# A change to a kernel

A Trainium2 kernel in Tile. Each change is traced through the code before it is run; then its result is given, and at the end why.

## The inputs

From the reference program:

~~~python
D_MODEL = 1024
BATCH = 1
SEQ = 2048
DEPTH = 1
N_Q_HEADS = 16
N_KV_HEADS = 2
HEAD_DIM = 64
Q_GROUP = N_Q_HEADS // N_KV_HEADS
ATTN_WIDTH = N_Q_HEADS * HEAD_DIM
KV_WIDTH = N_KV_HEADS * HEAD_DIM
WINDOW = 128
BLOCK = 128
NEG_INF = -1e30
NUM_BUCKETS = 32
MAX_DISTANCE = 128
POOL_WINDOWS = (2, 4, 8, 16)
N_POOL_GROUPS = 4
POOL_WIDTH = D_MODEL
POOL_GROUP_WIDTH = POOL_WIDTH // N_POOL_GROUPS
DEEPNORM_ALPHA = (2 * DEPTH) ** 0.25
DEEPNORM_BETA = (8 * DEPTH) ** -0.25
LN_EPS = 1e-5
SPLITS = (ATTN_WIDTH, KV_WIDTH, KV_WIDTH, ATTN_WIDTH, POOL_WIDTH, POOL_WIDTH, D_MODEL, D_MODEL)
IN_WIDTH = sum(SPLITS)
kernel_name = "hybrid_swa_sink_pool_deepnorm_adaln"
_drawn_inputs = setup_inputs
def setup_inputs(seed: int = 0) -> dict:
    key = jax.random.key(seed)
    ks = jax.random.split(key, 16)
    f32 = jnp.float32
    n = lambda k, shape: jax.random.normal(k, shape, f32)
    return {
        "x": n(ks[0], (BATCH, SEQ, D_MODEL)),
        "c": n(ks[1], (BATCH, D_MODEL)),
        "rel_bias": 0.5 * n(ks[2], (NUM_BUCKETS, N_Q_HEADS)),
        "w_ada": 0.1 * D_MODEL ** -0.5 * n(ks[3], (DEPTH, D_MODEL, 3 * D_MODEL)),
        "b_ada": 0.01 * n(ks[4], (DEPTH, 3 * D_MODEL)),
        "w_in": D_MODEL ** -0.5 * n(ks[5], (DEPTH, D_MODEL, IN_WIDTH)),
        "sinks": n(ks[6], (DEPTH, N_Q_HEADS)),
        "w_pool_mix": POOL_GROUP_WIDTH ** -0.5 * n(ks[7], (DEPTH, N_POOL_GROUPS, POOL_GROUP_WIDTH, POOL_GROUP_WIDTH)),
        "pool_scale": 1.0 + 0.1 * n(ks[8], (DEPTH, POOL_WIDTH)),
        "w_attn_proj": DEEPNORM_BETA * ATTN_WIDTH ** -0.5 * n(ks[9], (DEPTH, ATTN_WIDTH, D_MODEL)),
        "w_pool_proj": DEEPNORM_BETA * POOL_WIDTH ** -0.5 * n(ks[10], (DEPTH, POOL_WIDTH, D_MODEL)),
        "w_out": DEEPNORM_BETA * D_MODEL ** -0.5 * n(ks[11], (DEPTH, D_MODEL, D_MODEL)),
        "ln_gain": 1.0 + 0.02 * n(ks[12], (DEPTH, D_MODEL)),
        "ln_bias": 0.02 * n(ks[13], (DEPTH, D_MODEL)),
    }
def setup_inputs(seed=0):
    import zlib
    import numpy as np
    out = dict(_drawn_inputs(seed))
    spreads = {}
    factors = {'c': 4.439,
     'rel_bias': 8.0,
     'w_ada': 4.447,
     'b_ada': 8.0,
     'sinks': 8.0,
     'pool_scale': 7.063,
     'w_attn_proj': 3.191,
     'ln_gain': 2.89,
     'ln_bias': 2.747}
    for name, (base, spread) in spreads.items():
        noise = np.random.default_rng([zlib.crc32(name.encode()), seed]).standard_normal(out[name].shape)
        drawn = base * np.exp(spread * noise) if base else spread * noise
        out[name] = __import__('jax').numpy.asarray(drawn.astype(out[name].dtype))
    for name, factor in factors.items():
        out[name] = (out[name] * factor).astype(out[name].dtype)
    return out
~~~

## The kernel

This version passes the check below. Parts that the changes do not touch are left out, as marked.

~~~python
import math
from contextlib import ExitStack
import numpy as np
import concourse.bass as bass
import concourse.tile as tile
from concourse import mybir
from concourse.masks import make_identity
from concourse._compat import with_exitstack
F32 = mybir.dt.float32
F32R = mybir.dt.float32r
AF = mybir.ActivationFunctionType
ALU = mybir.AluOpType
PSUM = bass.MemoryType.PSUM
DRAM = bass.MemoryType.DRAM
P = 128
D = 1024
S = 2048
KT = D // P
CH = 512
NCH = S // CH
NB = CH // P
HEADS = 16
HD = 64
# ... lines 24 to 47 left out
def kernel_body(
# ... lines 49 to 55 left out
    wadat: bass.AP,
    wada: bass.AP,
# ... lines 58 to 61 left out
    mix: bass.AP,
    pscale: bass.AP,
    wap: bass.AP,
    wpp: bass.AP,
    wout: bass.AP,
    gain: bass.AP,
    lnb: bass.AP,
    out: bass.AP,
):
    nc = tc.nc
    pe, act, dve, pool, sp = (Ordered(tc, e) for e in (nc.tensor, nc.scalar, nc.vector, nc.gpsimd, nc.sync))
    dp = ctx.enter_context(tc.tile_pool(name="dp", bufs=1, space=DRAM))
    cp = ctx.enter_context(tc.tile_pool(name="cp", bufs=1))
    ps = ctx.enter_context(tc.tile_pool(name="ps", bufs=1, space=PSUM))
# ... lines 76 to 82 stand in the diff
    psc = cp.tile([P, KT], F32, name="psc")
    carry = cp.tile([P, KT, 16], F32, name="carry")
    fix = cp.tile([P, 4, 16], F32, name="fix")
    mhalf = cp.tile([P, 1], F32, name="mhalf")
    warm = cp.tile([P, 1], F32, name="warm")
    wmix_d = dp.tile([KT, P, 2, KT, P], F32, name="wmix_d")
    e_d = dp.tile([HEADS, ET], F32, name="e_d")
    e_rep = dp.tile([P, HEADS, ET], F32, name="e_rep")
    gate_d = dp.tile([KT, P], F32, name="gate_d")
    set_names = ("B11", "T1", "T2", "B21", "T3", "B22", "T4", "B12")
    def set_store(name):
        return {n: dp.tile([2, P, 2, CH], F32, name=f"{name}_{n}") for n in set_names}
    def split_store(name):
        return {n: dp.tile([4, P, 2, CH], F32, name=f"{name}_{n}_split") for n in set_names}
    b12_d = dp.tile([2, P, 2, CH], F32, name="b12_d")
# ... lines 98 to 102 left out
    gates_d = {n: dp.tile([2, KT, 2, P, CH], F32, name=f"{n}_d") for n in ("ag", "pg", "ma", "mp")}
    y_d = dp.tile([S // P, P, KT, P], F32, name="y_d")
    def as32(ap):
        return ap.bitcast(F32)
    def low(engine, dst, src, hi):
        engine.tensor_tensor(dst, src, as32(hi), ALU.subtract)
    def mm(*args, **kw):
        pe.matmul(*args, **kw)
    def mm3(acc, whi, wlo, uhi, ulo, start, stop, **kw):
        mm(acc, whi, uhi, start=start, stop=False, **kw)
        mm(acc, whi, ulo, start=False, stop=False, **kw)
        mm(acc, wlo, uhi, start=False, stop=stop, **kw)
    def bank(tag="mm"):
        return ps.tile([P, CH], F32, tag=tag, bufs={"mm": 4, "lg": 2, "pt": 1, "pv": 1}[tag], name=tag)
    class Pools:
        def __init__(self, name, **bufs):
            self.name, self.bufs = name, bufs
        def __enter__(self):
            self.stack = ExitStack()
            self.t = self.stack.enter_context(tc.tile_pool(name=self.name, bufs=1, reuse_waits="tile"))
# ... lines 123 to 125 left out
        def weights(self):
            return wp.tile([P, 3, CH], F32, tag="W", bufs=2, name="W")
        def last(self, own):
            return (self.t if own else wp).tile([P, CH], F32, tag="A22", bufs=2, name="A22")
        def split(self):
            return wp.tile([P, D], F32R, tag="wset", bufs=4, name="w_set")
        def spare(self, dt=F32):
            return self.t.tile([P, D], dt, tag="spare", bufs=self.bufs["spare"], name="spare")
        def c(self, name="c", dt=F32, tag="c"):
            return self.t.tile([P, CH], dt, tag=tag, bufs=self.bufs[tag], name=name)
        def p(self, name):
            return self.c(name, tag="p")
    def split_set(name, i, src, n=1, eng=None):
        a, d = eng or (nc.scalar, nc.vector)
        t = sets[name]
        dst = t[:, i : i + n]
        hi, lo = dst[:, :, 0, :], dst[:, :, 1, :]
# ... lines 143 to 146 left out
    def build(ph, name, half, src):
        r = ph.spare()
        nc.sync.dma_start(r, src[half].rearrange("p a b -> p (a b)"))
        split_set(name, 2 * half, r.rearrange("p (a b) -> p a b", a=2), 2)
    def fill_set(name, half, src, eng=None):
        dst = as32(sets[name][:, 2 * half : 2 * half + 2])
        (eng or nc.sync).dma_start(dst, src[2 * half : 2 * half + 2].rearrange("i p h c -> p i h c"))
    def put(store, name, i, src):
        sp.dma_start(store[name][i // 2, :, i % 2, :], src)
    def kept_parts(ph, dst, src):
# ... lines 157 to 161 left out
        def keep():
            for h in range(2):
                sp.dma_start(dst[:, h, :], as32(t[h]))
        return split, keep
    def sums_to(ph, store, i, load, work, b12):
# ... lines 167 to 169 left out
        def fetch():
            b.extend((ph.spare(), ph.spare()))
            for r in range(2):
                load(b[r], r)
        def sub(out, a, c):
            return lambda: pool.tensor_tensor(x(*out), x(*a), x(*c), ALU.subtract)
        todo = [(0, fetch), (3, lambda: work(b[0], 0)), (3.5, lambda: work(b[1], 1))]
        todo += [(at, sub(*z)) for at, z in (
# ... lines 178 to 182 left out
        for at, name, z in (
            (4, "B11", (0, 0)), (4.7, "B12", (0, 1)), (5.4, "B21", (1, 0)), (6.1, "B22", (1, 1)),
            (8.5, "T1", (0, 1)), (10, "T2", (1, 1)), (11.5, "T4", (1, 0)), (13, "T3", (0, 0)),
        ):
            if b12 or name != "B12":
                split, keep = kept_parts(ph, store[name][i], lambda z=z: x(*z))
                todo += [(at, split), (at + 1, keep)]
        return sorted(todo, key=lambda t: t[0])
    def resplit(ph, name, half):
        r = []
        def fetch():
            r.append(ph.spare())
            sp.dma_start(r[0], ain_d[0][name][half].rearrange("p a b -> p (a b)"))
        todo = [(0, fetch)]
        for j in range(2):
            split, keep = kept_parts(ph, ain0_d[name][2 * half + j], lambda j=j: r[0][:, j * CH : (j + 1) * CH])
            todo += [(3 + j, split), (4 + j, keep)]
        return todo
    class Quad:
        def __init__(self, srcs, consume):
            self.srcs, self.consume = srcs, consume
        def load(self, ph, own, q=nc.sync, e=nc.gpsimd):
            self.w, self.a22 = ph.weights(), ph.last(own)
            x = self.w
# ... lines 207 to 221 stand in the diff
            return self.w[:, 0:2]
        def third(self):
            return self.w[:, 0:3:2]
    def halves(hi, lo):
        return [(hi[:, x * CH : (x + 1) * CH], lo[:, x * CH : (x + 1) * CH]) for x in range(2)]
    def by_two(t):
        return t.rearrange("p (a c) -> p a c", a=2)
    def pair_split(ph, raw, a=nc.scalar, d=nc.vector):
        hi, lo = ph.split(), ph.split()
        a.copy(by_two(hi), raw)
        low(d, by_two(lo), raw, by_two(hi))
        return halves(hi, lo)
    def half_split(ph, raw):
        s = ph.split()
# ... lines 236 to 239 left out
    def product(acc, w, name, first=False, i0=0, i1=4):
        t = sets[name]
        hi, lo = w
        for i in range(i0, i1):
            cols = slice(i * P, (i + 1) * P)
            mm3(
                acc,
                hi[:, cols],
                lo[:, cols],
                t[:, i, 0, :],
                t[:, i, 1, :],
                first and i == 0,
# ... lines 252 to 254 left out
    def front(ph, q, tick):
        w = pair_split(ph, q.first())
        q.mid()
        a, b = bank(), bank()
        product(a, w[0], "B11", True)
        tick()
        product(b, w[1], "T1", True)
        tick()
        return a, b, None, None
    def back(ph, grp, opened, nxt, own, tick):
        st = []
        for q, (a, b, c, w) in zip(grp, opened):
# ... lines 267 to 269 left out
            if w is None:
                w = pair_split(ph, q.second())
                q.late()
            if c is None:
                c = bank("lg")
                product(c, w[1], "T2", True)
            tick()
            nc.vector.tensor_tensor(u2, c, u2, ALU.add)
            nc.gpsimd.tensor_tensor(p5, p5, u2, ALU.add)
            product(a, w[0], "B21")
            tick()
            q.consume(ph, 0, 0, a)
            st.append((q, b, c, u2, p5))
        for x, (q, b, c, u2, p5) in enumerate(st):
            w = pair_split(ph, q.third())
            if x < len(nxt):
                nxt[x].load(ph, own)
            product(c, w[1], "T3", True)
            tick()
            nc.vector.tensor_tensor(p5, c, p5, ALU.add)
            q.consume(ph, 1, 1, p5)
            product(b, w[0], "B22")
            tick()
            c12 = ph.c("c12")
            nc.vector.tensor_tensor(c12, b, u2, ALU.add)
            q.consume(ph, 0, 1, c12)
        for q in nxt[len(st) :]:
            q.load(ph, own)
        for q, b, c, u2, p5 in st:
            w = half_split(ph, q.a22)
            product(c, w, "T4")
            tick()
            nc.vector.tensor_tensor(u2, c, u2, ALU.add)
            q.consume(ph, 1, 0, u2)
    now, due = [0], []
    def defer(ticks, f):
        due.append((now[0] + ticks, len(due), f))
# ... lines 307 to 311 left out
    def ring(ph, groups, opened, hooks, nxt, after):
        pos = [0, 0]
        def tick():
            for f in hooks.get((pos[0], pos[1]), ()):
                f()
            for f in hooks.get((pos[0] - len(groups), pos[1]), ()):
# ... lines 318 to 321 left out
        for gi, grp in enumerate(groups):
            pos[:] = [gi, 0]
            own = gi % 2 == 0 and gi + 1 < len(groups)
            back(ph, grp, opened, (groups + [nxt])[gi + 1], own, tick)
            if gi + 1 < len(groups):
                opened = [front(ph, q, tick) for q in groups[gi + 1]]
# ... lines 328 to 331 left out
    def steps(hooks, groups, start, todo):
        sizes = [5 * len(g) + 2 * len(n) for g, n in zip(groups, groups[1:] + [[]])]
        for offset, f in todo:
            gi, at = 0, int(start + offset)
            while at >= sizes[gi]:
                at -= sizes[gi]
                gi += 1
            hooks.setdefault((gi, at), []).append(f)
    PLAN = (
        (0, "B11", 0), (1, "B11", 1), (2, "T1", 0), (4, "T1", 1), (5, "T2", 0), (6, "T2", 1), (8, "B21", 0),
        (9, "B21", 1), (11, "T3", 0), (12, "T3", 1), (14, "B22", 0), (15, "B22", 1), (17, "T4", 0), (18, "T4", 1),
# ... lines 343 to 348 left out
    def planned(hooks, ph, store, last):
        for p, name, half in PLAN:
            if (p < 14) != last:
                continue
            key = (-1, p) if last else (0, p - 14)
            hooks.setdefault(key, []).append(lambda name=name, half=half: set_half(ph, name, half, store))
        return hooks
    def kv_quad(s):
        vts = []
        def consume(ph, mi, t, src):
            if mi == 0:
                take_k(s, t, src)
            else:
                vt = ph.c("vt")
                nc.scalar.copy(vt, src)
                vts.append((t, vt))
        def turn(i):
            if s > 0 and i == 0:
                nc.vector.tensor_copy(vv[:, 0], vv[:, 2 * NB])
            turn_v(*vts[i])
        return Quad((win[TK], win[TV]), consume), turn
    def gate_quad(s, name, base, m, kind):
        def consume(ph, mi, t, src):
            g = ph.c("sig")
            nc.scalar.activation(g, src, AF.Sigmoid)
            if kind == "silu":
                nc.vector.tensor_tensor(g, g, src, ALU.mult)
            elif kind == "scaled":
                nc.vector.scalar_tensor_tensor(g, src, psc[:, m + mi : m + mi + 1], g, ALU.mult, ALU.mult)
            defer(2, lambda: sp.dma_start(gates_d[name][s, m + mi, t], g))
        return Quad((win[base + m], win[base + m + 1]), consume)
    def wide(ph, i):
        return ph.t.tile([P, D], F32, tag=f"wide{i}", bufs=1, name=f"wide{i}")
    def attn_quad(s, m):
        def consume(ph, mi, t, src):
# ... lines 384 to 388 left out
            nc.vector.tensor_tensor(ta[k][:, t * CH : (t + 1) * CH], src, g, ALU.mult)
        return Quad((wap[m], wap[m + 1]), consume)
    def pool_quad(s, m):
        def consume(ph, mi, t, src):
            g = ph.c("gp")
            nc.sync.dma_start(g, gates_d["mp"][s, m + mi, t])
            nc.vector.tensor_tensor(g, src, g, ALU.mult)
            dst = ta[m + mi][:, t * CH : (t + 1) * CH]
            nc.gpsimd.tensor_tensor(dst, g, dst, ALU.add)
            k = 8 * s + 4 * t
            nc.gpsimd.dma_start(
                y_d[k : k + 4, :, m + mi, :].rearrange("s p q -> p s q"), dst.rearrange("p (s q) -> p s q", s=4)
# ... lines 401 to 403 left out
    def load_z(ph, row):
        if row < S // P:
            zs[row] = [wide(ph, 2 + row % 6), 0]
            sp.dma_start(zs[row][0], xr[row * P : (row + 1) * P, :])
    def norm_row(ph, row, z):
        def small(name):
            return ph.t.tile([P, 1], F32, tag=name, bufs=2, name=name)
        total, mean, down, rs = (small(x) for x in ("total", "mean", "down", "rs"))
        def sums():
            act.activation(z, z, AF.Copy, accum_out=total)
        def squares():
            dve.tensor_scalar(mean, total, 1.0 / D, None, ALU.mult)
            dve.tensor_scalar(down, total, -1.0 / D, None, ALU.mult)
            act.activation(ph.spare(), z, AF.Square, bias=down, accum_out=rs)
        def power():
            dve.tensor_scalar(rs, rs, 1.0 / D, EPS, ALU.mult, ALU.add)
            pool.tensor_tensor(rs, rs, mhalf, ALU.pow)
            dve.scalar_tensor_tensor(z, z, mean, vec["gain"], ALU.subtract, ALU.mult)
        def scale():
            dve.scalar_tensor_tensor(z, z, rs, vec["lnb"], ALU.mult, ALU.add)
        def store():
            sp.dma_start(out[row * P : (row + 1) * P, :], z)
            defer(3, lambda: load_z(ph, row + 6))
        for at, f in ((1, sums), (2, squares), (3, power), (4, scale), (5, store)):
# ... lines 428 to 437 left out
    def turn_v(t, vt):
# ... lines 439 to 441 left out
        dst = vv[:, 1 + NB * t : 1 + NB * (t + 1)]
# ... lines 443 to 445 left out
    def take_k(s, t, kp):
# ... lines 447 to 449 left out
        for kv in range(2):
            src = kp[kv * HD : kv * HD + HD, :]
            for half in (kv, 1 - kv):
                dst = kk[half * HD : half * HD + HD, kv, :, c0 : c0 + CH]
# ... lines 454 to 474 left out
    def projection(us):
        acc = bank()
        def part(w, k0, k1):
            hi, lo = w
            for k in range(k0, k1):
                u = us[k // 4][:, k % 4]
                cols = slice(k * P, (k + 1) * P)
# ... lines 482 to 496 left out
    def attention(ph, s, q0, nxt):
# ... lines 498 to 546 left out
        def pool_diff(m, cur, acc):
            pl = cur[:, 16:]
# ... lines 549 to 554 left out
        def finish(kind, store, m, t, src, gate):
# ... lines 556 to 569 left out
            b11, t1, b21 = kept[kind, 0, 0], kept[kind, 0, 1], kept[kind, 1, 0]
# ... lines 571 to 573 left out
            later(store, "T4", i, b21)
            pool.tensor_tensor(b11, t1, b11, ALU.subtract)
            later(store, "T3", i, b11)
        def score_mms(j, b, q, qs):
            k0 = P if s == 0 and b == 0 else 0
            lg = bank("lg").rearrange("p (h k) -> p h k", h=2)
            for h in range(2):
                for hl in range(2):
                    mm(
                        lg[:, h, k0:],
                        qs[:, h, q * P : (q + 1) * P],
                        kk[:, j // 4, hl, b * P + k0 : (b + 2) * P],
# ... lines 586 to 588 left out
            return lg, k0
        def turn_mms(L, k0):
            pt = ps.tile([P, 2, 2, P], F32, tag="pt", bufs=1, name="pt")
            for hf in range(k0 // P, 2):
                for h in range(2):
                    pe.transpose(pt[:, hf, h, :], L[:, h, hf * P : (hf + 1) * P], ident)
            return pt
        def value_mms(j, b, k0, pth, ptl):
            pv = bank("pv")[:, 0 : 2 * P].rearrange("p (h q) -> p h q", h=2)
            todo = [(hf, x) for hf in range(k0 // P, 2) for x in (pth, ptl)]
            for n, (hf, x) in enumerate(todo):
                mm(pv, vv[:, b + hf, j // 4, :], x[:, hf], start=n == 0, stop=n == len(todo) - 1)
            return pv
        slots = []
        for j in range(KT):
            slots += [("mix", j, 0), ("mix", j, 1)]
            if j + 1 < KT:
                slots += [("q", j + 1, 0), ("q", j + 1, 1)]
        N = KT * 2 * NB
        U = 2 * NB
        def stage(kind, half, t):
            return tp.tile([P, CH], F32, tag=f"{kind}{half}{t}", bufs=1, name=f"{kind}{half}{t}")
# ... lines 611 to 613 left out
        tiles = {0: fetch(*slots[0][:2])}
        parts, accs, sums = {}, {}, {}
        lgs, exps, Ls, pvs, outs, ags, pgs = {}, {}, {}, {}, {}, {}, {}
        opened = []
# ... lines 618 to 620 left out
        def early_hi(x, which):
            hi, lo = ph.split(), ph.split()
            pre[x, which] = hi, lo
            act.copy(by_two(hi), nxt_group[x].first())
        def early_lo(x, which):
            hi, lo = pre[x, which]
            low(dve, by_two(lo), nxt_group[x].first(), by_two(hi))
            if which:
                nxt_group[x].late()
        def pair(x, which):
            return halves(*pre[x, which])
        def fill_one(n):
            x = (n - 60) // 2 if n < 64 else (n - 64) // 2
            if n < 64:
                if n % 2 == 0:
                    opened.append([bank(), bank(), None, None])
                k = (n - 60) % 3 == 0
                product(opened[x][k], pair(x, 0)[k], "T1" if k else "B11", True)
            elif n % 2 == 0 and x < 2:
                opened[x][2:] = [bank("lg"), pair(x, 1)]
                product(opened[x][2], pair(x, 1)[1], "T2", True)
        for n in range(N + 5):
            j, t, b = n // U, n // NB % 2, n % NB
            if n < N:
                lgs[n] = score_mms(j, n % U, b, qs[j, t])
            pt = None
            if n - 2 in Ls:
                L, k0 = Ls.pop(n - 2)
                pt = turn_mms(L, k0)
# ... lines 650 to 652 left out
            if n - 3 in pvs:
                pv = pvs.pop(n - 3)
                jj, tt, bb = (n - 3) // U, (n - 3) // NB % 2, (n - 3) % NB
                if bb == 0:
                    outs[jj, tt] = tp.tile([P, CH], F32, tag="o", bufs=2, name="o")
                if bb == 1:
                    ags[jj, tt] = ld("ag", gates_d["ag"][s, jj, tt])
                o2 = tp.tile([HD, 2, P], F32, tag="o2", bufs=2, name="o2")
                act.copy(o2, pv[HD:])
                for h in range(2):
                    dve.tensor_tensor(
                        outs[jj, tt][h * HD : (h + 1) * HD, bb * P : (bb + 1) * P], pv[0:HD, h, :], o2[:, h, :], ALU.add
# ... lines 665 to 668 left out
            if pt is not None:
                h0 = k0 // P
                pth = tp.tile([P, 2, 2, P], F32R, tag="pth", bufs=2, name="pth")
                ptl = tp.tile([P, 2, 2, P], F32R, tag="ptl", bufs=2, name="ptl")
                act.copy(pth[:, h0:], pt[:, h0:])
            if n < N:
                lg, c0 = lgs.pop(n)
                L = tp.tile([P, 2, 260], F32, tag="L", bufs=3, name="L")
                nm = tp.tile([P, 2], F32, tag="nm", bufs=4, name="nm")
                sm = tp.tile([P, 2], F32, tag="sm", bufs=4, name="sm")
                act.copy(L[:, :, 256], nsink[:, 2 * j : 2 * j + 2])
                for h in range(2):
                    dve.tensor_tensor_reduce(
                        L[:, h, c0:256],
                        lg[:, h, c0:],
# ... lines 684 to 686 left out
                        ALU.add,
# ... lines 688 to 699 left out
            if pt is not None:
                low(dve, ptl[:, h0:], pt[:, h0:], pth[:, h0:])
            if n - 1 in exps:
                E, e0, sm = exps.pop(n - 1)
                dve.tensor_scalar(E[:, 1, e0:256], E[:, 1, e0:256], sm[:, 1:2], None, ALU.mult)
                Ls[n - 1] = (E, e0)
            i = n // 2
            if i < len(slots):
                kind, m, st = slots[i]
                if n % 2 == 0:
                    accs[kind, m, st], parts[i] = projection(us[st])
                parts[i](tiles[i // 2][1:], 4 * (n % 2), 4 * (n % 2) + 4)
            elif n >= 60:
                fill_one(n)
            if pt is not None:
# ... lines 715 to 718 left out
            if w in tiles and tiles[w][0] is not None:
# ... lines 720 to 724 left out
            if n % U == 2 and j + 1 < KT:
                bts[j + 1] = bias_tile(j + 1)
            for st in range(2):
                if n % U == 6 + 2 * st - (U if st else 0) and (m := j + 1 - st) < KT and ("q", m, st) in accs:
# ... lines 729 to 732 left out
            for at, x, which in ((57, 0, 0), (60, 1, 0), (62, 0, 1), (64, 1, 1)):
                if n == at:
                    early_hi(x, which)
                if n == at + 1:
                    early_lo(x, which)
            if n in (59, 62):
                nxt_group[n // 62].mid()
            for st in range(2):
                if n % U == 3 + 2 * st and (j, st) in sums:
                    pgs[j, st] = ld("pg", gates_d["pg"][s, j, st])
                if n % U == ((4, 6 + (j + 1 < KT))[st]) and (j, st) in sums:
                    pl = pool_diff(j, sums.pop((j, st)), accs.pop(("mix", j, st)))
                    finish("p", pin_d[s], j, st, pl, pgs.pop((j, st)))
            for st in range(2):
                if n % U == 2 + 2 * st and ("mix", j, st) in accs:
                    sums[j, st] = pool_sums(j, st, accs["mix", j, st])
            for x in [x for x in outs if n == x[0] * U + x[1] * NB + NB + 2]:
                finish("a", ain_d[s], *x, outs.pop(x), ags.pop(x))
            if n in (26, 42):
                fill_set("T1", n // 42, nxt_store["T1"], sp)
            for start, name in ((57, "B11"), (58, "B21"), (59, "T2"), (61, "B22")):
                if n == start:
                    for half in range(2):
                        fill_set(name, half, nxt_store[name], sp)
            if n == 51:
                for q in nxt_group:
                    q.load(ph, False)
        for what in puts:
            put(*what)
        return opened
    make_identity(nc, ident)
    nc.vector.memset(mhalf, -0.5)
    nc.vector.memset(carry, 0.0)
    for g, w in enumerate(POOL_W):
        nc.vector.memset(fix[:, g, :], 1.0)
        for i in range(w - 1):
            nc.vector.memset(fix[:, g, i : i + 1], w / (i + 1.0))
    nc.scalar.activation(warm, mhalf, AF.Sigmoid)
    def fold_parts(ph, g):
        m, r, w = [], [], []
        def fetch(half):
            if half == 0:
                r.append(ph.c("mr"))
                sp.dma_start(r[0], mix[g])
            r.append(ph.spare())
            sp.dma_start(r[-1], wpt[g, half])
# ... lines 779 to 785 stand in the diff
            act.copy(w[0], r[-1])
            low(dve, w[1], r[-1], w[0])
        def fold(half):
            mhi, mlo = m
            hi, lo = w
            for i in range(0, 4, 2):
                acc = bank("pt" if i else "pv").rearrange("p (e c) -> p e c", e=2)
                for e in range(2):
                    for ct in range(2):
                        a0 = ct * CH + (i + e) * P
                        cols = slice(ct * 256, (ct + 1) * 256)
                        mm3(acc[:, e], hi[:, a0 : a0 + P], lo[:, a0 : a0 + P], mhi[:, cols], mlo[:, cols], ct == 0, ct == 1)
                src = acc.rearrange("p e (m d) -> p e m d", m=2)
                st = [ph.c(n, F32R).rearrange("p (m e d) -> p m e d", m=2, e=2) for n in ("st_hi", "st_lo")]
                by = [x.rearrange("p m e d -> p e m d") for x in st]
                nc.scalar.copy(by[0], src)
                low(nc.vector, by[1], src, by[0])
                k = 4 * half + i
                for hl in range(2):
                    dst = wmix_d[2 * g : 2 * g + 2, :, hl, k : k + 2, :].rearrange("m p k d -> p m k d")
                    nc.gpsimd.dma_start(dst, as32(st[hl]))
        return (
            (0, lambda: fetch(0)),
            (1, lambda: split(0)),
            (2, lambda: (fold(0), fetch(1))),
            (3, lambda: split(1)),
            (4, lambda: fold(1)),
        )
    def modulate(u, k):
        dve.tensor_scalar(u, u, mod[:, 8 + k : 9 + k], mod[:, k : k + 1], ALU.mult, ALU.add)
    def gate_quads(s):
        kv, turn = kv_quad(s)
        quads = [kv]
        for name, base, kind in (("ag", TAG, "silu"), ("pg", TPG, "scaled"), ("ma", TMA, ""), ("mp", TMP, "")):
            for m in range(0, KT, 2):
                quads.append(gate_quad(s, name, base, m, kind))
        groups = [quads[i : i + 2] for i in range(0, 14, 2)] + [quads[14:15], quads[15:17]]
        return groups, turn
    def cols(t, n):
        return t[:, n * CH : (n + 1) * CH]
    def gate_modulation(ph, m, cb):
        wa = []
        def fetch():
            wa.append(ph.spare())
            sp.dma_start(wa[0], wada[m])
        def work():
            dve.tensor_tensor_reduce(
# ... lines 833 to 846 stand in the diff
        act.dma_start(psc, pscale)
        act.dma_start(nsink, sinks.partition_broadcast(P))
        act.activation(sg, ct, AF.Sigmoid)
# ... lines 850 to 970 stand in the diff
            at(3 + j // 2, 3 + 5 * (j % 2), lambda j=j: spread_bias(j))
        for i in range(4):
            ks = (i, 4 + i)
            todo = sums_to(
                ph,
                u1_d,
                i,
                lambda x, r, ks=ks: sp.dma_start(x, xt[1, ks[r]]),
# ... lines 979 to 988 stand in the diff
        return ring(ph, groups, opened, hooks, [], lambda tick: first_q(ph, tick))
    def second_phase(ph, opened, groups, turn):
        hooks = {(1, 1 + 2 * i): [lambda i=i: turn(i)] for i in range(2)}
        for p, name, half in ((0, "T3", 0), (1, "T3", 1), (3, "T4", 0), (5, "T4", 1)):
            hooks.setdefault((0, p), []).append(lambda name=name, half=half: fill_set(name, half, u1_d[name]))
        cb = ph.t.tile([P, D], F32, tag="cb", bufs=1, name="cb")
        def gate_rows():
            nc.scalar.dma_start(gate_d.rearrange("k p -> p k"), mod[:, 16:24], allow_slow_non_contiguous=True)
            nc.scalar.dma_start(cb, gate_d.rearrange("k p -> (k p)").partition_broadcast(P))
        hooks[(0, 2)] = [gate_rows]
        def load_wo(x, k):
            for n in range(2):
                sp.dma_start(cols(x, n), wout[k, n])
        halves_of = [(name, half) for name in set_names[:-1] for half in range(2)]
        for i in range(4):
            ks = (i, 4 + i)
            todo = sums_to(
                ph,
                wo_d,
                i,
                lambda x, r, ks=ks: load_wo(x, ks[r]),
                lambda x, r: dve.tensor_tensor(x, x, cb, ALU.mult),
                False,
            )
            steps(hooks, groups, 5 + 26.5 * i, todo)
            for n in range(4):
                if halves_of:
                    steps(hooks, groups, 19 + 26.5 * i + 2.6 * n, resplit(ph, *halves_of.pop(0)))
        for half in range(2):
            hooks.setdefault((-1, 3 + half), []).append(lambda half=half: fill_set("T2", half, u1_d["B12"]))
        return ring(ph, groups, opened, hooks, [], lambda tick: first_q(ph, tick))
    def pairs(make):
# ... lines 1021 to 1036 stand in the diff
    with Pools("a0") as ph:
        gates1 = gate_quads(1)
        opened = attention(ph, 0, q0, (u1_d, gates1[0][0]))
    with Pools("g1", spare=2, p=4, c=5) as ph:
        late_sets(ph.t, "T4", "T3")
        q0 = second_phase(ph, opened, *gates1)
    with Pools("a1") as ph:
        attn0 = pairs(lambda m: attn_quad(0, m))
        opened = attention(ph, 1, q0, (ain0_d, attn0[0]))
    kv_stack.close()
    ta, vec = {}, {}
    with Pools("mix", spare=2, p=4, c=5) as ph:
        late_sets(ph.t, "T3", "T4")
        for k in range(4, KT):
            ta[k] = wide(ph, k)
        phases = []
        for s in range(2):
            phases.append((pairs(lambda m, s=s: attn_quad(s, m)) if s else attn0, ain_d[s]))
            phases.append((pairs(lambda m, s=s: pool_quad(s, m)), pin_d[s]))
        outs = [out_quad(k) for k in range(0, S // P, 2)]
        phases.append(([outs[i : i + 2] for i in range(0, 8, 2)], wo_d))
        for i, (groups, store) in enumerate(phases):
            hooks = {}
            if i == 0:
                for p, name, half in ((0, "T3", 0), (1, "T3", 1), (3, "T4", 0), (5, "T4", 1)):
                    hooks.setdefault((0, p), []).append(lambda name=name, half=half: fill_set(name, half, ain0_d[name]))
            else:
                planned(hooks, ph, store, False)
            after, nxt = None, []
            if i + 1 < len(phases):
                planned(hooks, ph, phases[i + 1][1], True)
# ... lines 1068 to 1077 left out
            opened = ring(ph, groups, opened, hooks, nxt, after)
_INS = ['xt', 'xr', 'c', 'ccol', 'relT', 'wadat', 'wada', 'bada', 'win', 'wpt', 'sinks', 'mix', 'pscale', 'wap', 'wpp', 'wout', 'gain', 'lnb']
_OUT = (S, D)
def kernel(**inputs):
    import concourse.bacc as _bacc
    import concourse.tile as _tile
    from concourse.bass_utils import run_bass_kernel_spmd as _run
    a = {k: np.asarray(v) for k, v in inputs.items()}
    x = a["x"][0]
    wi = a["w_in"][0]
    def m_tiles(w, order=range(KT)):
        return w.reshape(KT, P, -1, P)[list(order)].transpose(2, 1, 0, 3).reshape(-1, P, D)
    by_halves = (0, 2, 4, 6, 1, 3, 5, 7)
    pin = 2 * D + 2 * P
    laid = {
        "xt": x.reshape(2, 2, CH, KT, P).transpose(0, 3, 4, 1, 2).reshape(2, KT, P, 2 * CH),
        "xr": x,
# ... lines 1095 to 1101 stand in the diff
        "wpt": wi[:, pin : pin + D].T.reshape(4, 2, P, 2, CH).transpose(0, 3, 2, 1, 4).reshape(4, 2, P, D),
        "sinks": a["sinks"][0],
        "mix": a["w_pool_mix"][0].reshape(4, 2, P, 256).transpose(0, 2, 1, 3).reshape(4, P, 512),
        "pscale": a["pool_scale"][0].reshape(KT, P).T,
        "wap": m_tiles(a["w_attn_proj"][0], by_halves),
        "wpp": m_tiles(a["w_pool_proj"][0], by_halves),
        "wout": a["w_out"][0].reshape(KT, P, 2, CH).transpose(0, 2, 1, 3),
        "gain": a["ln_gain"][0],
        "lnb": a["ln_bias"][0],
    }
    nc = _bacc.Bacc("TRN2", target_bir_lowering=False, num_devices=1)
    arrays, args = {}, []
    for name in _INS:
        v = np.ascontiguousarray(laid[name])
        arrays[f"in_{name}_dram"] = v
        args.append(nc.dram_tensor(f"in_{name}_dram", v.shape, mybir.dt.from_np(v.dtype), kind="ExternalInput").ap())
    args.append(nc.dram_tensor("out_0_dram", _OUT, F32, kind="ExternalOutput").ap())
# ... lines 1119 to 1121 left out
    return r.results[0]["out_0_dram"].reshape(1, S, D)
~~~

## The check

Each version is built for the chip and then run in the instruction-level simulator with its race detector on. The run must end, and the outputs must be finite and agree with the reference within bounds. A version can fail by a data race, a semaphore race, a deadlock, NaN or inf, wrong values, a read of memory that it has not written, or a refusal by the build. The simulator fills memory that was never written with NaN and refuses most reads of bytes that still belong to an earlier tile. Tile gives a tile its slot at its first write; tiles of one tag take their slots in the order in which the code first writes them, while other ready work may be reordered; a deadlock over slots is found when the kernel is built.

## Change 1, to the kernel above

~~~diff
--- before.py
+++ after.py
@@ -76,7 +76,7 @@
     wp = ctx.enter_context(tc.tile_pool(name="wp", bufs=1))
     def set_tile(pl, n):
         return pl.tile([P, 4, 2, CH], F32R, tag=f"set_{n}", name=f"set_{n}")
-    sets = {n: set_tile(cp, n) for n in ("B11", "T1", "T2", "B21", "B22")}
+    sets = {n: set_tile(cp, n) for n in ("B11", "T1", "T2", "B21")}
     ident = cp.tile([P, P], F32, name="ident")
     mod = cp.tile([P, 24], F32, name="mod")
     nsink = cp.tile([P, HEADS], F32, name="nsink")
@@ -207,15 +207,18 @@
             q.dma_start(x[:, 2, :], self.srcs[1][:, 0:CH])
             q.dma_start(self.a22, self.srcs[1][:, CH:])
             q.dma_start(x[:, 0, :], self.srcs[0][:, 0:CH])
-            e.tensor_tensor(x[:, 1, :], x[:, 2, :], self.a22, ALU.add)
+            if e is not None:
+                self.sum1(e)
+        def sum1(self, e):
+            e.tensor_tensor(self.w[:, 1, :], self.w[:, 2, :], self.a22, ALU.add)
         def mid(self, q=nc.gpsimd, e=nc.gpsimd):
             x = self.w
             e.tensor_tensor(x[:, 1, :], x[:, 1, :], x[:, 0, :], ALU.subtract)
             e.tensor_tensor(x[:, 2, :], x[:, 0, :], x[:, 2, :], ALU.subtract)
             q.dma_start(x[:, 0, :], self.srcs[0][:, CH:])
-        def late(self):
+        def late(self, e=nc.gpsimd):
             x = self.w
-            nc.gpsimd.tensor_tensor(x[:, 0, :], x[:, 0, :], x[:, 1, :], ALU.subtract)
+            e.tensor_tensor(x[:, 0, :], x[:, 0, :], x[:, 1, :], ALU.subtract)
         def first(self):
             return self.w[:, 0:2]
         def second(self):
@@ -779,7 +782,7 @@
         def split(half):
             if half == 0:
                 for n in ("mhi", "mlo"):
-                    m.append(ph.t.tile([P, CH], F32R, tag="A22", bufs=2, name=n))
+                    m.append(wp.tile([P, CH], F32R, tag="A22", bufs=2, name=n))
                 act.copy(m[0], r[0])
                 low(dve, m[1], r[0], m[0])
             w[:] = ph.split(), ph.split()
@@ -833,14 +836,17 @@
                 wa[0], wa[0], cb, 1.0, mod[:, m : m + 1], ALU.mult, ALU.add, mod[:, m : m + 1]
             )
         return (0, fetch), (3, work)
-    def head(ph, places):
+    def head(ph):
         ct = ph.t.tile([P, KT], F32, tag="ct", bufs=1, name="ct")
         sg = ph.t.tile([P, KT], F32, tag="sg", bufs=1, name="sg")
         cb = ph.t.tile([P, D], F32, tag="cb", bufs=1, name="cb")
-        count = [0]
-        def place():
-            count[0] += 1
-            return places[(count[0] - 1) % len(places)]
+        big = kvp.tile([P, 4 * (P + 2 * CH)], F32, tag="kk", name="head_kk")
+        small = kvp.tile([P, 2 * (2 * NB + 1) * P], F32, tag="vv", name="head_vv")
+        early = [pl.tile([P, 4 * D], F32, tag=f"set_{n}", name=f"head_{n}") for n, pl in (("B22", cp), ("T3", ph.t), ("T4", ph.t))]
+        places = [t[:, i * D : (i + 1) * D] for t in (*early, big) for i in range(4)]
+        ws = [places[2 * k : 2 * k + 2] for k in range(KT)]
+        late = [small[:, i * D : (i + 1) * D] for i in range(2)]
+        by_pe = KT + 6
         sp.dma_start(ct, ccol)
         sp.dma_start(cb, c.partition_broadcast(P))
         act.dma_start(mod, bada)
@@ -850,121 +856,123 @@
         dve.tensor_tensor(ct, ct, sg, ALU.mult)
         dve.tensor_scalar(mod[:, KT:], mod[:, KT:], 1.0, None, ALU.add)
         dve.tensor_scalar(nsink, nsink, -1.0, None, ALU.mult)
-        cg = [t for t in (places[5][:, 0:CH], places[5][:, CH:])]
-        for h in range(2):
-            act.activation(cg[h], cols(cb, h), AF.Sigmoid)
-            dve.tensor_tensor(cols(cb, h), cols(cb, h), cg[h], ALU.mult)
-        ws, xs, ts = {}, {}, {}
-        by_pe = (0, 4, 1, 5, 2, 6)
-        def load_w(k):
-            ws[k] = place(), place()
-            sp.dma_start(ws[k][0], (wadat if k in by_pe else wada)[k])
-            sp.dma_start(ws[k][1], wada[KT + k])
-        def load_x(k):
-            if k in (0, 1, 6):
-                t = ph.spare()
+        act.activation(late[0], cb, AF.Sigmoid)
+        dve.tensor_tensor(cb, cb, late[0], ALU.mult)
+        xs, ts, sums, starts = {}, {}, {}, []
+        def load(k):
+            for w, m in zip(ws[k], (k, KT + k)):
+                sp.dma_start(w, (wadat if m < by_pe else wada)[m])
+            if k in (0, 1, 6, 7):
+                t = ph.spare() if k < 2 else late[k - 6]
                 xs[k] = cols(t, 0), cols(t, 1)
                 sp.dma_start(t, xt[0, k])
                 return
-            xs[k] = [ph.p("x") if k in (4, 5, 7) else ph.c("x") for h in range(2)]
+            if k < 4:
+                xs[k] = [ph.c("x") for h in range(2)]
+            else:
+                xs[k] = [big[:, 4 * D :] if k == 5 else ph.c("x"), ph.last(True)]
             for h, x in enumerate(xs[k]):
                 sp.dma_start(x, cols(xt[0, k], h))
-        sums = {}
         def pe_modulation(k):
-            if k not in by_pe:
-                return
-            sums[k] = bank(("pv", "pt", "lg", "lg")[by_pe.index(k) % 4])
-            for i in range(KT):
-                mm(sums[k][:, 0:1], ws[k][0][:, i * P : (i + 1) * P], ct[:, i : i + 1], start=i == 0, stop=i == KT - 1)
+            sums[k] = bank(("pv", "pt", "lg", "lg")[k % 4])
+            for n, m in enumerate((k, KT + k)):
+                if m < by_pe:
+                    for i in range(KT):
+                        mm(
+                            sums[k][:, n : n + 1],
+                            ws[k][n][:, i * P : (i + 1) * P],
+                            ct[:, i : i + 1],
+                            start=i == 0,
+                            stop=i == KT - 1,
+                        )
         def modulation(k):
-            for m, wa in ((KT + k, ws[k][1]), (k, ws[k][0])):
-                if m in by_pe:
-                    dve.tensor_tensor(mod[:, k : k + 1], mod[:, k : k + 1], sums[k][:, 0:1], ALU.add)
-                else:
-                    dve.tensor_tensor_reduce(
-                        wa, wa, cb, 1.0, mod[:, m : m + 1], ALU.mult, ALU.add, mod[:, m : m + 1]
-                    )
             m = KT + k
+            if m < by_pe:
+                both = mod.rearrange("p (a k) -> p a k", a=3)[:, 0:2, k]
+                dve.tensor_tensor(both, both, sums[k][:, 0:2], ALU.add)
+            else:
+                w = ws[k][1]
+                dve.tensor_tensor_reduce(w, w, cb, 1.0, mod[:, m : m + 1], ALU.mult, ALU.add, mod[:, m : m + 1])
+                dve.tensor_tensor(mod[:, k : k + 1], mod[:, k : k + 1], sums[k][:, 0:1], ALU.add)
             for x in xs[k]:
                 act.activation(x, x, AF.Identity, bias=mod[:, k : k + 1], scale=mod[:, m : m + 1])
         def minus(dst, a, b):
-            pool.tensor_tensor(dst, a, b, ALU.subtract)
+            dve.tensor_tensor(dst, a, b, ALU.subtract)
         def parts(name, i, src):
             split_set(name, i, src, eng=(act, dve))
+        def upper(i):
+            pe_modulation(i)
+            modulation(i)
+            b11, b12 = xs[i]
+            t = ts[i] = ph.p("t")
+            parts("B11", i, b11)
+            minus(t, b12, b11)
+            pool.dma_start(b12_d[i // 2, :, i % 2, :], b12)
+            parts("T1", i, t)
+        def lower(i):
+            pe_modulation(4 + i)
+            modulation(4 + i)
+            b21, b22 = xs[4 + i]
+            parts("B21", i, b21)
+            minus(ts[i], b22, ts[i])
+            parts("T2", i, ts[i])
         def rest_sums(i):
-            b11, b12 = xs[i]
-            b21, t = xs[4 + i][0], ts[i]
-            pool.dma_start(b12_d[i // 2, :, i % 2, :], b12)
-            minus(b11, t, b11)
-            minus(b21, b21, t)
-        def rest_parts(i):
-            parts("B22", i, xs[4 + i][1])
-            parts("T3", i, xs[i][0])
-            parts("T4", i, xs[4 + i][0])
+            minus(xs[i][0], ts[i], xs[i][0])
+            minus(xs[4 + i][0], xs[4 + i][0], ts[i])
         groups, turn = gate_quads(0)
         grp = groups[0]
-        starts = []
-        opened = [(bank(), bank(), None, None) for q in grp]
+        opened = [[bank(), bank(), None, None] for q in grp]
         def products(i):
             for w, (a, b, _, _) in zip(starts, opened):
                 product(a, w[0], "B11", True, i, i + 1)
                 product(b, w[1], "T1", True, i, i + 1)
-        load_w(0)
-        load_x(0)
-        load_w(4)
-        load_x(4)
+        for k in range(KT):
+            load(k)
+            if k < 2:
+                grp[k].load(ph, False, sp, None)
+        upper(0)
+        upper(1)
         for q in grp:
-            q.load(ph, False, sp, pool)
-        load_w(1)
-        load_x(1)
-        pe_modulation(0)
-        pe_modulation(4)
-        modulation(0)
-        load_w(5)
-        load_x(5)
-        for i in range(4):
-            t = ts[i] = ph.last(True)
-            minus(t, xs[i][1], xs[i][0])
-            parts("B11", i, xs[i][0])
-            if i > 0:
-                rest_sums(i - 1)
-            modulation(4 + i)
-            if i == 0:
-                load_w(2)
-                load_x(2)
-            if i == 1:
-                load_w(3)
-                load_x(3)
-            parts("T1", i, t)
-            minus(t, xs[4 + i][1], t)
-            if i < 3:
-                pe_modulation(i + 1)
-                pe_modulation(i + 5)
-            parts("B21", i, xs[4 + i][0])
-            if i == 0:
-                for q in grp:
-                    starts.append(pair_split(ph, q.first(), act, dve))
-            if i in (1, 2):
-                grp[i - 1].mid(pool, pool)
-            products(i)
-            if i < 3:
-                modulation(i + 1)
-            if i < 2:
-                load_w(6 + i)
-            parts("T2", i, t)
-            if i > 0:
-                rest_parts(i - 1)
-            if i == 1:
-                load_x(6)
-                load_x(7)
+            q.sum1(dve)
+            starts.append(pair_split(ph, q.first(), act, dve))
+        upper(2)
+        products(0)
+        for q in grp:
+            q.mid(pool, pool)
+        upper(3)
+        products(1)
+        lower(0)
+        products(2)
+        lower(1)
+        products(3)
+        rest_sums(0)
+        lower(2)
+        rest_sums(1)
+        for x, q in enumerate(grp):
+            if x:
+                lower(3)
+            opened[x][3] = pair_split(ph, q.second(), act, dve)
+            q.late(pool)
         rest_sums(3)
-        return groups, turn, opened, cb, lambda: rest_parts(3)
+        rest_sums(2)
+        late_sets(cp, "B22")
+        late_sets(ph.t, "T3", "T4")
+        parts("T4", 1, xs[5][0])
+        rest = [
+            lambda name=name, src=src, ks=ks: [parts(name, i, src(i)) for i in ks]
+            for name, src, ks in (
+                ("T3", lambda i: xs[i][0], range(4)),
+                ("B22", lambda i: xs[4 + i][1], range(4)),
+                ("T4", lambda i: xs[4 + i][0], (0, 2, 3)),
+            )
+        ]
+        return groups, turn, opened, cb, rest
     def first_phase(ph, groups, turn, opened, cb, rest):
         hooks = {}
         def at(group, pos, f):
             hooks.setdefault((group, pos), []).append(f)
         for g in range(4):
-            steps(hooks, groups, 28 * g, fold_parts(ph, g))
+            steps(hooks, groups, (14, 42, 70, 94)[g], fold_parts(ph, g))
         for i in range(2):
             at(1, 1 + 2 * i, lambda i=i: turn(i))
         for j in range(KT):
@@ -979,10 +987,11 @@
                 lambda x, r, ks=ks: modulate(x, ks[r]),
                 True,
             )
-            steps(hooks, groups, 28 * i + 5, todo)
+            steps(hooks, groups, (1, 29, 57, 80)[i], todo)
         for i in range(8):
-            steps(hooks, groups, 28 * (i // 2) + 21 + i % 2, gate_modulation(ph, 2 * KT + i, cb))
-        at(0, 1, rest)
+            steps(hooks, groups, 28 * (i // 2) + 20 + i % 2, gate_modulation(ph, 2 * KT + i, cb))
+        for n, f in zip((1, 2, 4), rest):
+            at(0, n, f)
         at(0, 3, lambda: bias_rows(ph))
         for half in range(2):
             at(-1, 3 + half, lambda half=half: build(ph, "T2", half, b12_d))
@@ -1021,16 +1030,11 @@
         return [[make(m), make(m + 2)] for m in (0, 4)]
     kv_stack = ExitStack()
     kvp = kv_stack.enter_context(tc.tile_pool(name="kvp", bufs=1))
-    def places():
-        big = kvp.tile([P, 4 * (P + 2 * CH)], F32, tag="kk", name="head_kk")
-        small = kvp.tile([P, 2 * (2 * NB + 1) * P], F32, tag="vv", name="head_vv")
-        return [t[:, i * D : (i + 1) * D] for t, n in ((big, 4), (small, 2)) for i in range(n)]
     def late_sets(pl, *names):
         for n in names:
             sets[n] = set_tile(pl, n)
     with Pools("g0", spare=2, p=4, c=5) as ph:
-        late_sets(ph.t, "T4", "T3")
-        started = head(ph, places())
+        started = head(ph)
         kk = kvp.tile([P, 2, 2, P + 2 * CH], F32R, tag="kk", name="kk")
         vv = kvp.tile([P, 2 * NB + 1, 2, P], F32R, tag="vv", name="vv")
         q0 = first_phase(ph, *started)
@@ -1095,7 +1099,7 @@
         "c": a["c"][0],
         "ccol": a["c"][0].reshape(KT, P).T,
         "relT": a["rel_bias"].T,
-        "wadat": m_tiles(a["w_ada"][0][:, : 8 * P]),
+        "wadat": m_tiles(a["w_ada"][0][:, : 14 * P]),
         "wada": a["w_ada"][0].T.reshape(24, P, D),
         "bada": a["b_ada"][0].reshape(24, P).T,
         "win": np.concatenate([m_tiles(wi[:, :pin]), m_tiles(wi[:, pin + D :])]),
~~~

### Trace

1. The diff, in order.
 - `sets` loses "B22" at the start.
 - `Quad.load` may skip its sum, now in `sum1`. `late` gains an engine argument.
 - `fold_parts` takes `mhi`, `mlo` from `wp` tag "A22" (2 slots) instead of `ph.t`.
 - `head` is rewritten. Scratch is in tags set_B22 (cp), set_T3 and set_T4 (ph.t), kk and vv (kvp). Fourteen modulation tiles go through PE, in banks pv, pt, lg, lg.
 - `rest` becomes three deferred hooks. Fold steps move to 14, 42, 70, 94, sums to 1, 29, 57, 80, gate modulation to 28n+20.
 - `places()` goes, and `late_sets` moves inside `head`. `wadat` grows to 14 tiles.

2. Scratch sizes. `early` gives 3 tiles of 4·D fp32 = 16384 bytes. A set is 4·2·512 = 4096 elements, the same, so no tag grows. `big` is 4·(128+1024) = 4608 columns: four slices of 1024 plus `big[:, 4 * D :]` of 512, exactly one CH. `small` is 2·9·128 = 2304, and `late` takes 2048. `places` has 12+4 = 16 entries and `ws[7]` takes 14 and 15. Indices close.

3. Slots of x. k=0,1 take spare (2). k=2,3 take four c, k=4 one c, total 5 of 5. k=4,5 take `ph.last(True)`, 2 of 2. k=6,7 take `late`. `ph.p("t")` takes 4 of 4. All fit with no reuse inside `head`. `late[0]` first holds the sigmoid of cb, read by the dve multiply. The load of x 6 is a tracked overwrite of the same tile, and its predecessors on sp (cb, ct) are already issued. No cycle.

4. Modulation layout. For k=0, m is 0 and 8, both < 14. For k=5, 5 and 13. For k=6, 6 by PE and 14 by reduce. `wadat` comes from `m_tiles` of 14·128 columns, giving [14, 128, 1024] with column block i holding input rows i·128.., matching `ct[:, i : i + 1]`. `wada[m]` for 14, 15 is the row form, multiplied by cb. `mod.rearrange(...)[:, 0:2, k]` names columns k and 8+k, matching sums columns 0 and 1. The `+1` and the bias are there before the add. Values close.

5. Does the second group's `start=True` spoil column 0? Groups n=0 and n=1 run one after the other. The Trainium skill's PSUM page says first_mm clears bits over the bank, not data, and column 0 gets no later matmul. The add reads only columns 0:2, with one PSUM input on VectorE, which is legal. Bank pv is reused at k=4 after `modulation(0)` read it. Closed.

6. Algebra. `upper`: t = b12 − b11, split to B11 and T1, b12 stored. `lower`: t = b22 − t, split to T2. `rest_sums`: b11 becomes t − b11, b21 becomes b21 − t, as before. b11 is overwritten after its B11 split and b21 after its B21 split. `rest_sums(0)` follows `lower(0)`, `(1)` follows `lower(1)`, and 3 and 2 follow `lower(3)` and `lower(2)`. Products: `products(0)` to `(3)` all follow their `upper(i)`. Closed.

7. Weights. `sum1(dve)` writes w[1] before `pair_split` of `first()`. `mid` follows both splits and refills w[0]. `starts` holds all 4 wset slots. The split of `second()` needs slots that `products(3)` frees, and those matmuls are already issued. `late` comes after that split. In `back`, w is not None, so late is not repeated. c is None, so T2 runs there with `bank("lg")`. Entries are four long. Closed.

8. Deferred splits against products. In group 0, ticks 0,1 are quad 0's T2 and B21, ticks 2,3 quad 1's. T3 is split at tick 1, and its first product follows tick 3. B22 is split at tick 2; its first product follows tick 4. T4 indices 0,2,3 are split at tick 4 and index 1 in `head`; its first product follows tick 7. Every index 0..3 is written first.

9. Is a source overwritten before its split? `xs[5][0]` lies in kk's slot, which `take_k` writes in group 0, yet its T4 split is issued in `head`. ws 6 and 7, also there, are read in `lower(2)` and `lower(3)`. xs 6 and 7 lie in vv's slot. B22 and T4 splits are at ticks 2 and 4, and `turn_v` is at (1,1). ph.t A22 (xs 4 and 5, second halves) is read at tick 2, and group 1's own load comes after tick 3. Sets B22, T3, T4 reuse slots whose scratch readers, `ws[0..5]`, are all in `head`. Closed.

10. Spare at (0,1). The `sums_to` fetch is appended before the T3 rest hook. Its sp DMA waits for the split reading `xs[0][0]`, issued after it on act and dve. Neither engine's earlier work needs that DMA, so this is a wait without a cycle. The modulate at tick 4 needs only that DMA.

11. wp A22 against fold. Sizes are 14 for groups 0–5, 12, 9, 10. Fold at 14 is (1,0), its m tiles are written at (1,1), and fold(1) is at (1,4). Group 0's a22 tiles are consumed; group 1's are in ph.t since own was True. Group 2's load (own False, wp) comes after tick 3, before fold(1) in code. It waits for fold(1). Does fold(1) need it? Its inputs are fetch(1) at tick 2 and split(1) at tick 3, and the PE work ahead is T3 of group 1. No cycle. 42 and 70 give (3,0) and (5,0), the same.

12. Fold 94 is (6,10), m at (6,11). Group 6's a22 tiles in wp are read by `half_split` before ticks 8 and 9. fold(0), split(1), fold(1) fall at (7,0), (7,1), (7,2). Group 8's load into wp comes after tick 1 and waits only for fold(1). Closed.

13. Spare at 14. Fold's fetch at (1,0) precedes the T3 split of sums 0 (1+13 = 14) in code, because fold hooks are appended first. The sp DMA of wpt waits for the last readers of sums 0's second spare, the T4 split at 12 and the pool subtract at 13. Could the split wait for a later sp instruction? T4's keep is at 13, already issued. Gate stores deferred by 2 from group 0's last consume, after tick 9, fire before (1,0). The vt tiles hold 2 of 5 c slots until (1,1) and (1,3), leaving 3: mr plus two for a kept pair, if it uses c (its lines are left out). No cycle on the printed lines. At 80, sums 3's second spare waits for the modulation work at the same tick on dve, which needs nothing from it.

14. Gate modulation: 20, 21 follow fold(1) at 18, and work at 23, 24 precedes the fetch at 29. 104, 105 end at 108 of 115. All hooks land inside the phase.

15. Weighing. No fault follows from the printed lines. The riskiest new access is T4's late read of xs 6, 7 and 5 from kvp scratch, closed by `parts("T4", 1, xs[5][0])` and the tick-4 hook ahead of `turn` at (1,1). The remaining risk is a slot cycle at step 14 through the left-out kept_parts. The forecast is a pass.

Verdict before the run: it passes the check (chance of passing: 80 in 100).

### Result

The version passed the check.

## Why change 1 passed

A near version deadlocked:

~~~text
DeadlockException: Deadlock detected!
Tile W_3606 (needed by I-3607, InstDMACopy from kernel.py::516) is waiting for a slot of tag 'W' (without tag= or offset=, a tile's tag is its name) of pool 'wp' (bufs=2); all of that tag's slots are held by W_3058, W_3114.
Tile mlo_3100 (needed by I-3102, InstTensorTensor from kernel.py::46) is waiting for a slot of tag 'A22' of pool 'wp' (bufs=2); all of that tag's slots are held by A22_3059, mhi_3099.
If the tiles on a line above must be live at the same time, raise bufs= for their tag or give some of them another tag.
  line 1123, in kernel: with _tile.TileContext(nc) as tc:
~~~

From that version to this one:

~~~diff
--- before.py
+++ after.py
@@ -973,5 +973,5 @@
             hooks.setdefault((group, pos), []).append(f)
         for g in range(4):
-            steps(hooks, groups, 28 * g + 14, fold_parts(ph, g))
+            steps(hooks, groups, (14, 42, 70, 94)[g], fold_parts(ph, g))
         for i in range(2):
             at(1, 1 + 2 * i, lambda i=i: turn(i))
@@ -988,5 +988,5 @@
                 True,
             )
-            steps(hooks, groups, 28 * i + 1, todo)
+            steps(hooks, groups, (1, 29, 57, 80)[i], todo)
         for i in range(8):
             steps(hooks, groups, 28 * (i // 2) + 20 + i % 2, gate_modulation(ph, 2 * KT + i, cb))
~~~

The riskiest place is `wp` tag "A22", which has 2 slots. `fold_parts` now puts `mhi` and `mlo` there, beside the `a22` tiles that groups with `own` False load.

In the near version the last fold starts at 98. Groups 0 to 7 have sizes 14 (six times), 12 and 9, so 98 is (7,2) and the m tiles are written at (7,3). Group 7 holds one quad and loads group 8's first quad after tick 1, which likely is A22_3059. Then `mhi` takes the other slot and `mlo` has none. A22_3059 is freed only by group 8's `half_split`, which comes later in the ordered work than `low(dve, m[1], r[0], m[0])`. The message prints those two holders.

The passing line is `(14, 42, 70, 94)[g]`. The m tiles come at 95, (6,11), after group 6's `half_split` calls, which precede ticks 8 and 9. `fold(1)` is at (7,2), and group 8's load waits only for it. Group 7's own tiles are in `ph.t`, because `own` is True at group 6.

The move of the sums from 85 to 80 puts their T3 split at 93, before the fold's fetch at 94 asks for a spare. Sums at 85 with the fold at 94 is not run. The deciding rule, that a tile waits until a slot of its tag is released, comes from the message.

On a chip. No chip run of this version is shown, and a pass in the simulator leaves that open.

The trace in hindsight. The forecast was right. Steps 11 and 12 decided it: they give (6,11) for the last m tiles and (7,2) for `fold(1)`, and both recount correctly.

Step 15 is false where it says "a slot cycle at step 14 through the left-out kept_parts": that doubt stands in step 13, and step 14 treats gate modulation. Step 15 also ranks the `kvp` scratch read as the riskiest access, while the near run shows that the A22 order is the tight place.

Step 13 rested partly on the left-out lines of `kept_parts`, with its "if it uses c". The pass settles that no slot cycle arises there.

To carry over. When scratch tiles move into a two-slot tag that a weight pipeline also uses, place their first write and last read among that pipeline's loads for every group, the short groups at the end included.
